# A change to a kernel

A Trainium2 kernel in Tile. Each change is traced through the code before it is run; then its result is given, and at the end why.

## The inputs

From the reference program:

~~~python
D_MODEL = 1024
BATCH = 1
SEQ = 2048
DEPTH = 1
GRID_W = 64
CTX_LEN = 256
N_MIXERS = 3
MIX_SHORTCONV = 0
MIX_HYENA = 1
MIX_ATTN = 2
CONV_W = 3
EPS = 1e-6
HY_ORDER = 2
HY_EMB = 33
HY_BANDS = (HY_EMB - 1) // 2
HY_FILTER_HIDDEN = 64
HY_FAST_DECAY = 0.3
HY_SLOW_DECAY = 1.5
HY_TARGET = 1e-2
HEAD_DIM = 128
N_Q_HEADS = D_MODEL // HEAD_DIM
N_KV_HEADS = 2
Q_PER_KV = N_Q_HEADS // N_KV_HEADS
AXIS_DIM = HEAD_DIM // 2
ROPE_THETA = 10000.0
Q_BLOCK = 128
N_EXPERTS = 16
EC_CAPACITY_FACTOR = 2
D_EXPERT = D_MODEL
kernel_name = "hybrid_conv_hyena_gqa_ec_moe_dit"
_drawn_inputs = setup_inputs
def setup_inputs(seed: int = 0) -> dict:
    key = jax.random.key(seed)
    ks = iter(jax.random.split(key, 40))
    D, F = D_MODEL, D_EXPERT
    nA, nB, nC = (len(_layers_of(k)) for k in range(N_MIXERS))
    QKV = (N_Q_HEADS + 2 * N_KV_HEADS) * HEAD_DIM
    def nrm(shape, s):
        return jax.random.normal(next(ks), shape, jnp.float32) * s
    return {
        "x": nrm((BATCH, SEQ, D), 1.0),
        "c": nrm((BATCH, D), 1.0),
        "ctx": nrm((BATCH, CTX_LEN, D), 1.0),
        "c_ctx": nrm((D,), 1.0),
        "ada_w": nrm((DEPTH, D, 6 * D), 0.5 * D ** -0.5),
        "ada_b": nrm((DEPTH, 6 * D), 0.01),
        "norm_g": 1.0 + nrm((DEPTH, 2, D), 0.02),
        "sc_w_in": nrm((nA, D, 3 * D), D ** -0.5),
        "sc_conv": nrm((nA, CONV_W, D), CONV_W ** -0.5),
        "sc_w_out": nrm((nA, D, D), D ** -0.5),
        "hy_w_in": nrm((nB, D, (HY_ORDER + 1) * D), D ** -0.5),
        "hy_conv": nrm((nB, CONV_W, (HY_ORDER + 1) * D), CONV_W ** -0.5),
        "hy_f_w1": nrm((nB, HY_EMB, HY_FILTER_HIDDEN), HY_EMB ** -0.5),
        "hy_f_b1": nrm((nB, HY_FILTER_HIDDEN), 0.02),
        "hy_f_w2": nrm((nB, HY_FILTER_HIDDEN, HY_FILTER_HIDDEN), HY_FILTER_HIDDEN ** -0.5),
        "hy_f_b2": nrm((nB, HY_FILTER_HIDDEN), 0.02),
        "hy_f_w3": nrm((nB, HY_FILTER_HIDDEN, 2 * HY_ORDER * D), HY_FILTER_HIDDEN ** -0.5),
        "hy_sin_freq": 1.0 + nrm((nB, HY_FILTER_HIDDEN), 0.02),
        "hy_skip": nrm((nB, HY_ORDER, D), 1.0),
        "hy_w_out": nrm((nB, D, D), D ** -0.5),
        "at_w_qkv": nrm((nC, D, QKV), D ** -0.5),
        "at_q_g": 1.0 + nrm((nC, HEAD_DIM), 0.02),
        "at_k_g": 1.0 + nrm((nC, HEAD_DIM), 0.02),
        "at_w_o": nrm((nC, N_Q_HEADS * HEAD_DIM, D), (N_Q_HEADS * HEAD_DIM) ** -0.5),
        "moe_router": nrm((DEPTH, D, N_EXPERTS), D ** -0.5),
        "moe_w_gate": nrm((DEPTH, N_EXPERTS, D, F), D ** -0.5),
        "moe_w_up": nrm((DEPTH, N_EXPERTS, D, F), D ** -0.5),
        "moe_w_down": nrm((DEPTH, N_EXPERTS, F, D), F ** -0.5),
    }
def setup_inputs(seed=0):
    import zlib
    import numpy as np
    out = dict(_drawn_inputs(seed))
    spreads = {}
    factors = {'ada_b': 3.664, 'norm_g': 4.03}
    for name, (base, spread) in spreads.items():
        noise = np.random.default_rng([zlib.crc32(name.encode()), seed]).standard_normal(out[name].shape)
        drawn = base * np.exp(spread * noise) if base else spread * noise
        out[name] = jnp.asarray(drawn.astype(out[name].dtype))
    for name, factor in factors.items():
        out[name] = (out[name] * factor).astype(out[name].dtype)
    return out
~~~

## The kernel

This version passes the check below. Parts that the changes do not touch are left out, as marked.

~~~python
from contextlib import ExitStack
import concourse.bass as bass
import concourse.tile as tile
from concourse import mybir
from concourse._compat import with_exitstack
F32 = mybir.dt.float32
F32R = mybir.dt.float32r
BF = mybir.dt.bfloat16
I32 = mybir.dt.int32
U16 = mybir.dt.uint16
AF = mybir.ActivationFunctionType
ALU = mybir.AluOpType
AX = mybir.AxisListType
PSUM = bass.MemoryType.PSUM
P = 128
D = 1024
L = 2048
E = 16
CAP = 256
KD = D // P
NB = L // P
NQ = 4
QT = L // NQ
EPS = 1e-6
LOW = 14
N_HI = 8
N_LO = 7
NF = 2
FEW = 21
LOW_FEW = 13
N_FEW = (4, 3)
N_DMA = NB - 3
N_FOUR = N_DMA // 4 * 4
N_GROUP = 7
AHEAD = 3, 4
PLAIN = 8
def dram(src, offset, ap):
    return bass.AP(tensor=src.tensor, offset=src.offset + offset, ap=ap)
@with_exitstack
def block_kernel(ctx: ExitStack, tc, x, c, ada_w, ada_b, norm_g, w_in, conv, w_out, router, wg, wu, wd, out):
    nc = tc.nc
    ctx.enter_context(tc.manual_schedule())
    consts = ctx.enter_context(tc.tile_pool(name="consts", bufs=1))
    wpool = ctx.enter_context(tc.tile_pool(name="weights", bufs=1))
    mm = ctx.enter_context(tc.tile_pool(name="mm", bufs=6, space=PSUM))
    tp = ctx.enter_context(tc.tile_pool(name="tp", bufs=2, space=PSUM))
    small = ctx.enter_context(tc.tile_pool(name="small", bufs=2))
    n_raw, n_split = 3, 8
    vscr = tc.dram_tile([P, KD, L], F32, name="vscr")
# ... lines 50 to 56 stand in the diff
    nc.vector.tensor_scalar(identf, jp, 0.0, None, op0=ALU.is_equal)
    ones_f = consts.tile([P, P], F32, name="ones_f")
    nc.vector.memset(ones_f, 1.0)
    spacer = consts.tile([1, 1], F32, name="spacer")
    mhalf = consts.tile([P, 1], F32, name="mhalf")
    nc.gpsimd.memset(mhalf, -0.5)
    def row_cols(name, parts, eng=nc.sync):
        t = consts.tile([P, P], F32, name=name)
        nc.gpsimd.memset(t, 0.0)
        r = 0
        for src, offset, n in parts:
            eng.dma_start(t[r:r + n], dram(src, offset, [[P, n], [1, P]]))
            r += n
        return t, r
    def to_cols(name, t, r):
        pt = tp.tile([P, P], F32, name="prow", tag="tp")
        nc.tensor.transpose(pt, t, identf)
        cols = consts.tile([P, r], F32, name=name)
        nc.vector.tensor_copy(cols, pt[:, 0:r])
        return cols
    c_col = to_cols("c_col", *row_cols("c_row", [(c, 0, 8)]))
    s_col = consts.tile([P, 8], F32, name="s_col")
    nc.scalar.activation(s_col, c_col, AF.Exp, scale=-1.0)
    nc.vector.tensor_scalar(s_col, s_col, 1.0, None, op0=ALU.add)
    nc.vector.reciprocal(s_col, s_col)
    nc.vector.tensor_mul(s_col, s_col, c_col)
    A1 = consts.tile([P, 8], F32, name="A1")
    sh1 = consts.tile([P, 8], F32, name="sh1")
    g2b = consts.tile([P, D], F32, name="g2b")
    affh = consts.tile([P, 2, E, 8], F32, name="aff")
    affq = consts.tile([P, 4, 2, NF, 8], F32, name="affq")
# ... lines 88 to 90 left out
    parts = identf.rearrange("p (b h e) -> p h b e", b=4, h=2)
# ... lines 92 to 94 left out
    def constants(scratch):
        before = consts.tile([P, P], BF, name="before")
        nc.vector.tensor_scalar(before, jp, 0.0, None, op0=ALU.is_gt)
# ... lines 98 to 125 left out
        mult = consts.tile([P, 5], F32, name="mult")
        nc.gpsimd.iota(mult, pattern=[[4, 5]], base=1, channel_multiplier=0, allow_small_or_imprecise_dtypes=True)
        yield
        nc.vector.tensor_scalar(mult, mult, repf, None, op0=ALU.add)
        stepq = consts.tile([P, N_FEW[0] + N_FEW[1], 3], F32, name="stepq")
        biasq = consts.tile([P, N_FEW[0] + N_FEW[1], 2], F32, name="biasq")
        for i in range(N_FEW[0] + N_FEW[1]):
# ... lines 133 to 138 left out
            nc.gpsimd.tensor_scalar(biasq[:, i], mult[:, 3:5], -st, 0.5 * unit, op0=ALU.mult, op1=ALU.add)
# ... lines 140 to 148 left out
        bias = consts.tile([P, N_HI + N_LO, 2], F32, name="bias")
        for i in range(N_HI + N_LO):
# ... lines 151 to 154 left out
            for j in range(2):
                nc.gpsimd.memset(bias[:, i, j:j + 1], 0.5 * (float(1 << LOW) if i < N_HI else 1.0) - (j + 2) * st)
# ... lines 157 to 172 left out
        return before, ones_b, tri, slot_r, step, bias, need, zero1, cnts, aux, same, quick
    pieces, n_load, n_high, n_done = [], 6, 6, 6
    ws_of = {}
    def add_piece(src, offset, ap, shape):
        pieces.append((src, offset, ap, shape))
# ... lines 178 to 182 left out
    def load_piece(i):
        src, offset, ap, shape = pieces[i]
# ... lines 185 to 190 left out
        load_by[0].dma_start(t, dram(src, offset, ap))
        raws[i] = t
    load_end = [6]
    def load_here(t):
        nonlocal n_load
        i = n_load
        src, offset, ap, shape = pieces[i]
        nc.sync.dma_start(t, dram(src, offset, ap))
        raws[i] = t
        extra.append(i)
# ... lines 201 to 214 left out
    def split_low(i, eng=None, part=0, n=1):
# ... lines 216 to 219 left out
        s = slice(part * w, (part + 1) * w)
        (eng or nc.vector).tensor_sub(t[:, 1, ..., s], raw[..., s], t[:, 0, ..., s].bitcast(F32))
        if part == n - 1:
            raws.pop(i)
# ... lines 224 to 227 left out
    def split_to(i, eng=None):
        while n_done <= min(i, len(pieces) - 1):
            split_low(n_done, eng)
# ... lines 231 to 234 left out
    for m, ct in [(0, 0)] * 6 + [x for u in units for x in u]:
        add_piece(w_in, m * D + ct * P, [[3 * D, P], [3 * D * P, KD], [1, P]], [KD, P])
    w_o = [add_piece(w_out, k * P * D, [[D, P], [1, D]], [D]) for k in range(KD)]
    w_moe = {}
    def add_moe(m, e, h):
        for kk in range(KD // 2):
            for mm_ in (m if isinstance(m, tuple) else (m,)):
                w_moe[mm_, e, h, kk] = add_piece((wg, wu, wd)[mm_], (e * D + 2 * kk * P) * D + h * QT,
                                                 [[D, P], [P * D, 2], [1, QT]], [2, QT])
# ... lines 244 to 249 left out
    def rstd_of(src, junk, eng=None):
        ss = small.tile([P, 2], F32, name="ss", tag="ss", bufs=4)
        if eng:
            eng.scalar_tensor_tensor(junk, src, 1.0, src, op0=ALU.mult, op1=ALU.mult, accum_out=ss[:, 0:1])
        else:
            nc.scalar.activation(junk, src, AF.Square, accum_out=ss[:, 0:1])
        nc.gpsimd.tensor_scalar(ss[:, 1:2], ss[:, 0:1], 1.0 / D, EPS, op0=ALU.mult, op1=ALU.add)
# ... lines 257 to 259 left out
    def keys_of(tile_, pS, low):
        n = pS.shape[1]
        part = tile_("part", I32, 2 * n).rearrange("p (h n) -> p h n", h=2)
        nc.vector.tensor_scalar(part[:, 0], pS.bitcast(I32), low, low, op0=ALU.logical_shift_right,
                                op1=ALU.logical_shift_left)
        nc.vector.tensor_scalar(part[:, 1], pS.bitcast(I32), (1 << low) - 1, None, op0=ALU.bitwise_and)
        keys = tile_("keys", F32, 2 * n).rearrange("p (h n) -> p h n", h=2)
        nc.vector.tensor_copy(keys, part)
# ... lines 268 to 276 left out
    def search_few(scratch, keys, work):
# ... lines 278 to 280 left out
        for part in range(2):
            key = keys[:, 0]
            if part:
                nc.vector.scalar_tensor_tensor(key, key, found[0], keys[:, 1], op0=ALU.add, op1=ALU.add)
            unit = 1.0 if part else float(1 << LOW_FEW)
            first_it = part * N_FEW[0]
            neg, nb = zero1, biasq[:, first_it]
            for i in range(N_FEW[part]):
                it, last = first_it + i, i == N_FEW[part] - 1
                st = unit * float(FEW) ** (N_FEW[part] - 1 - i)
                cnt = small_tile("cntq", 2, 5)
                for j in (3, 4, 0, 1, 2):
                    hit = scratch(j, n)
                    if j < 3:
                        nc.vector.scalar_tensor_tensor(hit, key, neg, stepq[:, it, j:j + 1].to_broadcast([P, n]),
                                                       op0=ALU.add, op1=ALU.is_ge, accum_out=cnt[:, j:j + 1])
                    else:
                        with nc.allow_low_precision(reason="integers up to 256"):
                            nc.scalar.activation(hit, key, AF.Sign, bias=nb[:, j - 3:j - 2],
# ... lines 300 to 304 left out
                pc = tp.tile([P, 20], F32, name="pc", tag="tp")
                nc.tensor.matmul(pc, sameq, each.rearrange("p o j -> p (o j)"), start=True, stop=True)
                if not last:
                    nbase = small_tile("nbase", n=2)
                    nc.vector.tensor_scalar(nbase, biasq[:, it + 1], neg, None, op0=ALU.add)
# ... lines 310 to 312 left out
                if not last:
                    nb = small_tile("nb", n=2)
                    nc.vector.scalar_tensor_tensor(nb, hd[:, 20:21].to_broadcast([P, 2]), -st, nbase, op0=ALU.mult,
                                                   op1=ALU.add)
                nn = small_tile("neg", 4)
                nc.vector.tensor_scalar(nn, hd[:, 20:21], -st, neg, op0=ALU.mult, op1=ALU.add)
                neg = nn
            found.append(neg)
        return bits_of(*found)
    def spread(thr, pick_):
        pT = tp.tile([P, P], F32, name="pT", tag="tp")
        nc.tensor.transpose(pT, thr.to_broadcast([P, P]), identf)
# ... lines 325 to 327 left out
    with tc.tile_pool(name="mix", bufs=1) as mix, ExitStack() as ctx_mixd:
        def b4(name, shape=[P, D]):
            return mix.tile(shape, F32, name=name, tag="b4", bufs=4)
        def hl_tile(shape, dt=F32R, name="hl"):
            return mix.tile(shape, dt, name=name, tag="hl", bufs=19)
# ... lines 333 to 340 left out
        def junk_tile():
            return m2("junk", D, BF)
# ... lines 343 to 346 left out
        B11, T1, T2, B21, T3, B22, T4, B12 = range(N_GROUP + 1)
        def load_x(q, b0=0, b1=4):
            xq.setdefault(q, [])
            pair_ = None
            for b in range(b0, b1):
                if q == 1:
                    pair_ = big_tile([P, 2, D], F32, "xt") if b % 2 == 0 else pair_
                    t = pair_[:, b % 2]
                else:
                    t = b4("xt")
                nc.sync.dma_start(t, x[0, q * QT + b * P:q * QT + (b + 1) * P, :])
                xq[q].append(t)
        def norm_x(q, b, eng=None, r=None):
            t = xq[q][b]
            r = r or rstd_of(t, junk_tile())
            if eng is nc.scalar:
# ... lines 363 to 366 left out
        def turn_x(q, k):
            pt = pt_hl[q, k] = tp.tile([P, QT], F32, name="pt", tag="tp")
            for b in range(4):
                nc.tensor.transpose(pt[:, b * P:(b + 1) * P], xq[q][b][:, k * P:(k + 1) * P], identf)
        def scale_x(q, k):
            pt, full = pt_hl.pop((q, k)), m2("full")
            t = hl[q, k] = hl_tile([P, 2, QT])
            nc.scalar.activation(t[:, 0], pt, AF.Identity, scale=A1[:, k:k + 1], bias=sh1[:, k:k + 1])
            nc.scalar.activation(full, pt, AF.Identity, scale=A1[:, k:k + 1], bias=sh1[:, k:k + 1])
# ... lines 376 to 379 left out
        def to_hl(q, k):
            turn_x(q, k)
            pt, j = pt_hl.pop((q, k)), k % 4
            if k < 4:
                fulls[j] = b4("fb", [P, 2, QT])
            full = fulls[j][:, k // 4]
            t = hl[q, k] = hl_tile([P, 2, QT])
            nc.scalar.activation(t[:, 0], pt, AF.Identity, scale=A1[:, k:k + 1], bias=sh1[:, k:k + 1])
            nc.scalar.activation(full, pt, AF.Identity, scale=A1[:, k:k + 1], bias=sh1[:, k:k + 1])
# ... lines 389 to 393 left out
        def load_ada_cols(g):
            k0, n = groups[g]
            ada_t[g] = []
            for r in range(0, KD, 2):
                t = hl_tile([P, 2, 2, n * P], F32)
                ada_t[g].append(t)
                for j in range(2):
                    nc.sync.dma_start(t[:, j], dram(ada_w, (r + j) * P * 6 * D + k0 * P,
                                                    [[6 * D, P], [D, 2], [1, n * P]]))
        def ada_row(g, r):
            return ada_t[g][r // 2][:, r % 2].rearrange("p h c -> p (h c)")
        def ada_cols(g, r0, r1):
            for r in range(r0, r1):
# ... lines 407 to 412 left out
                else:
                    nc.vector.scalar_tensor_tensor(ada_a[g], ada_row(g, r), s_col[:, r:r + 1], ada_a[g],
                                                   op0=ALU.mult, op1=ALU.add)
            if r1 == KD:
                ada_t.pop(g)
        pcols = {}
        def ada_mm(g, v, col):
            n, new = groups[g][1], g not in pcols
            if new:
                pcols[g] = tp.tile([P, 2, n], F32, name="pcol", tag="tp")
# ... lines 423 to 427 left out
        def ada_sum(g):
            ada_mm(g, ada_a.pop(g), ones_f[:, 0:1])
        def ada_fix(g, j):
            k = groups[g][0] + j
            s = slice(k, k + 1)
            nc.scalar.activation(sh1[:, s], pcols[g][:, 0, j:j + 1], AF.Identity, bias=bsh_col[:, s])
            nc.scalar.activation(A1[:, s], pcols[g][:, 1, j:j + 1], AF.Identity, bias=A0[:, s], scale=g0_col[:, s])
            if j == groups[g][1] - 1:
                pcols.pop(g)
        def in_mm(ps, q, W, k):
            t = hl[q, k]
            for m in range(3):
                wh, wl = W(k, m)
                nc.tensor.matmul(ps[m], wh, t[:, 0], start=(k == 0), stop=False)
                nc.tensor.matmul(ps[m], wl, t[:, 0], start=False, stop=False)
            for m in range(3):
                nc.tensor.matmul(ps[m], W(k, m)[0], t[:, 1], start=False, stop=(k == KD - 1))
        def in_out(ps, q, ct):
            pb, pc, pv = ps
            last = q == NQ - 1
            n = QT + 1 if last else QT
            cs = m2("cs")
            nc.scalar.activation(cs, pc, AF.Copy)
            u = m2("u", QT + 3)
            nc.gpsimd.tensor_copy(u[:, 0:2], carry[:, ct, 0:2])
            nc.vector.tensor_mul(u[:, 2:2 + QT], cs, pv)
            if last:
                nc.gpsimd.memset(u[:, QT + 2:QT + 3], 0.0)
            y = m2("y", QT + 1)
            nc.scalar.activation(y[:, 0:n], u[:, 1:1 + n], AF.Copy, scale=cw[1][:, ct:ct + 1])
            nc.vector.scalar_tensor_tensor(y[:, 0:n], u[:, 0:n], cw[0][:, ct:ct + 1], y[:, 0:n],
                                           op0=ALU.mult, op1=ALU.add)
            nc.vector.scalar_tensor_tensor(y[:, 0:n], u[:, 2:2 + n], cw[2][:, ct:ct + 1], y[:, 0:n],
                                           op0=ALU.mult, op1=ALU.add)
            nc.vector.tensor_mul(y[:, 1:n], y[:, 1:n], pb[:, 0:n - 1])
            t0 = q * QT
            if q:
                nc.gpsimd.tensor_mul(y[:, 0:1], y[:, 0:1], carry[:, ct, 2:3])
                nc.gpsimd.dma_start(vscr[:, ct, t0 - 1:t0 - 1 + n], y[:, 0:n])
            else:
                nc.gpsimd.dma_start(vscr[:, ct, 0:n - 1], y[:, 1:n])
# ... lines 469 to 503 stand in the diff
        def W_chan(ct):
            return lambda k, m: tuple(w_pair[m, k // 4][:, j, k % 4, ct * P:(ct + 1) * P] for j in range(2))
        def load_w(g):
            for m in range(3):
                if g == 0:
                    w_raw[m, 0] = wpool.tile([P, 4, 2 * P], F32, name="raw", tag="raw", bufs=n_raw)
                elif g == 2:
                    w_raw[m, 1] = hl_tile([P, 4, 2 * P], F32)
                nc.sync.dma_start(w_raw[m, g // 2][:, 2 * (g % 2):2 * (g % 2) + 2],
                                  dram(w_in, 2 * g * P * 3 * D + m * D, [[3 * D, P], [3 * D * P, 2], [1, 2 * P]]))
        def part_w(g, m):
            return w_pair[m, g // 2], w_raw[m, g // 2], slice(2 * (g % 2), 2 * (g % 2) + 2)
        def high_w(g, ms=range(3)):
            for m in ms:
                if g % 2 == 0:
                    w_pair[m, g // 2] = wpool.tile([P, 2, 4, 2 * P], F32R, name="ws", tag="ws", bufs=n_split)
                t, raw, s = part_w(g, m)
                nc.scalar.activation(t[:, 0, s], raw[:, s], AF.Copy)
        def low_w(g, m):
            t, raw, s = part_w(g, m)
            nc.vector.tensor_sub(t[:, 1, s], raw[:, s], t[:, 0, s].bitcast(F32))
        def wake(n):
            t = mm.tile([P, QT], F32, name="pm", tag="mm")
            for i in range(n):
                nc.tensor.transpose(t[:, 0:P], xq[0][0][:, 0:P], identf)
        def keep(k, full):
            nc.gpsimd.dma_start(fscr[0][(B11, B21)[k // 4], k % 4], full)
        def mm_pair(i, k):
            in_mm(pair[i], 0, W_chan(i), k)
        load_x(0)
# ... lines 534 to 537 left out
        vrow, nr = row_cols("v_row", [(ada_b, 0, 16), (norm_g, 0, 8), (conv, 0, 24)], nc.gpsimd)
        rs = [rstd_of(xq[0][b], junk_tile(), nc.vector if b % 2 else None) for b in range(3)]
        norm_x(0, 0, nc.scalar, rs[0])
        rs.append(rstd_of(xq[0][3], junk_tile(), nc.vector))
# ... lines 542 to 548 left out
        nc.vector.scalar_tensor_tensor(A0, bsc_col, 1.0, g0_col, op0=ALU.add, op1=ALU.mult)
# ... lines 550 to 577 left out
            mm_pair(0, k)
            turn_x(0, k + 1)
            full = scale_x(0, k + 1)
            if more_g:
                ada_cols(g + 1, 1, 5)
            low_x(0, k + 1, full)
            keep(k + 1, full)
            mm_pair(1, k)
            if more_g:
                turn_x(0, k + 2)
                high_w(g + 1)
                ada_cols(g + 1, 5, KD)
            else:
                for b in range(4):
                    norm_x(1, b, None if b % 2 else nc.scalar, rs[b])
            mm_pair(0, k + 1)
            if g < 2:
                load_ada_cols(g + 2)
                load_w(g + 2)
            if g == 1:
                load_x(1)
            if more_g:
                ada_sum(g + 1)
                low_w(g + 1, 0)
            else:
                in_out(pair[0], 0, 0)
                to_hl(1, 0)
            mm_pair(1, k + 1)
        to_hl(1, 1)
        to_hl(1, 2)
# ... lines 608 to 621 stand in the diff
            if t + 1 < KD:
                ada_load(g, t + 1, eng)
        rows_F = {}
        def full_x(q, k, dst):
            pt = pt_hl.pop((q, k))
            nc.scalar.activation(dst, pt, AF.Identity, scale=A1[:, k:k + 1], bias=sh1[:, k:k + 1])
        def save_full(j):
            t = hl_tile([P, 2, QT], F32, "fx")
            for h in range(2):
                turn_x(2, j + 4 * h)
                full_x(2, j + 4 * h, t[:, h])
            for h in range(2):
                nc.gpsimd.dma_start(fscr[1][(B11, B21)[h], j], t[:, h])
        def load_other(ps_, j):
            rows_F[j] = hl_tile([P, 2, QT], F32, "fy")
            for h in range(2):
                nc.sync.dma_start(rows_F[j][:, h], fscr[ps_][(B11, B21)[h], j])
        grp, full_of, big_of = [{}, {}], {}, {}
        def home(ps_, g, j):
            if g in (T1, T2, T3, T4, B12):
                if j % 2 == 0:
                    big_of[ps_, g] = big_tile([P, 2, 2, QT], name="tg")
                t = big_of[ps_, g][:, j % 2]
            else:
                t = hl_tile([P, 2, QT], name="tg")
            grp[ps_][g, j] = t
            return t
        def first_sums(j):
            f, lo = fulls.pop(j), rows_F.pop(j)
            t = tsum[j] = wide("tsum", [P, 2, QT])
# ... lines 652 to 658 left out
        def first_split(j):
            t, t1 = tsum.pop(j), home(0, T1, j)
# ... lines 661 to 664 left out
        def rstd_to(q, b):
            rstds[q, b] = rstd_of(xq[q][b], hl_tile([P, D], BF, "junk"))
        def save_other(j):
            hi = hi_of[j] = hl_tile([P, 2, QT], F32, "fx")
# ... lines 669 to 671 left out
        def save_sums(j):
            lo = lo_of[j] = rows_F.pop(j)
# ... lines 674 to 682 left out
        def save_last(j):
            hi, lo = hi_of.pop(j), lo_of.pop(j)
# ... lines 685 to 688 left out
        def load_full(s):
            if s < len(halves):
                ps_, g, i = halves[s]
                full_of[s] = b4("fu", [P, 2, QT])
                nc.sync.dma_start(full_of[s], fscr[ps_][g, 2 * i:2 * i + 2].rearrange("j p t -> p j t"))
        def split_full(s):
            ps_, g, i = halves[s]
            f = full_of.pop(s)
# ... lines 697 to 711 left out
        def piece_done(i):
            nonlocal n_high, n_done
            raws.pop(i)
# ... lines 715 to 717 left out
        jobs = [(u, i) for u in range(len(units)) for i in range(4 if u == PLAIN else N_GROUP)]
# ... lines 719 to 725 left out
        def make_block(u, i):
            a, b = first_s + 2 * u, first_s + 2 * u + 1
            t = blk[u, i] = hl_tile([P, 2, KD // 2, P], name="sb")
# ... lines 729 to 741 left out
            elif i == 1:
                nc.vector.tensor_sub(raw_half(b, 0), raw_half(b, 0), raw_half(a, 0))
            elif i == 3:
                nc.vector.tensor_sub(raw_half(a, 0), raw_half(b, 1), raw_half(b, 0))
            elif i == 4:
                nc.vector.tensor_sub(raw_half(b, 0), raw_half(a, 1), raw_half(b, 0))
                piece_done(a)
            elif i == 6:
# ... lines 750 to 757 left out
        def at(n, f):
            later.setdefault(n, []).append(f)
# ... lines 760 to 768 left out
        def conv_rest(ps_, ct, c, v):
            n = 2 * QT + ps_
            nc.vector.scalar_tensor_tensor(c[:, 0:n], v[:, 0:n], cw[0][:, ct:ct + 1], c[:, 0:n],
                                           op0=ALU.mult, op1=ALU.add)
            nc.vector.scalar_tensor_tensor(c[:, 0:n], v[:, 2:2 + n], cw[2][:, ct:ct + 1], c[:, 0:n],
                                           op0=ALU.mult, op1=ALU.add)
            if not ps_:
                nc.vector.tensor_copy(carry[:, ct, 0:2], v[:, n:n + 2])
        def conv_gate(ps_, ct, gate):
            n = 2 * QT + ps_
            c = convs.pop(ct)
# ... lines 780 to 786 left out
        def behind_unit(u, n, x, y):
            (m, ct), (_, ct2) = units[u]
            ps_ = int(u > PLAIN)
            if m == 0:
                at(n + 1, lambda: conv_gate(ps_, ct, x))
                at(n + 2, lambda: conv_gate(ps_, ct2, y))
            else:
                convs[ct] = x
                at(n + 1, lambda: conv_start(ps_, ct, x, y))
                at(n + 2, lambda: conv_tap(ps_, ct, x, y))
                at(n + 3, lambda: conv_rest(ps_, ct, x, y))
        q0, q1 = slice(2, 2 + QT), slice(2 + QT, 2 + 2 * QT)
        def unit_step(u, i, st, n):
# ... lines 800 to 803 left out
            product(o, blk.pop((u, i)), [gs[i, j] for j in range(KD // 2)], i in (0, 1, 3), True)
# ... lines 805 to 807 left out
            if i in (0, 1, 2, 4, 6):
                dst = {0: (x, q0), 1: (y, q1), 2: (x, q1), 4: (y, q0), 6: (y, q0)}[i]
                nc.scalar.activation(dst[0][:, dst[1]], o, AF.Copy)
            if i in (3, 4, 5):
                at(n + 1, lambda: nc.vector.tensor_add(*((x[:, q0], x[:, q0], o), (y[:, q1], y[:, q1], y[:, q0]),
                                                         (x[:, q1], x[:, q1], o))[i - 3]))
            elif i == 6:
                behind_unit(u, n, x, y)
        def plain_step(u, i, st, n):
# ... lines 817 to 822 left out
            if i > 3:
                blk.pop((u, i % 4))
            if i % 2:
                dst = st["xy"[i // 2 % 2]]
                nc.scalar.activation(dst[:, q1 if i > 3 else q0], st["o"], AF.Copy)
# ... lines 828 to 853 left out
                        first_split(3)
                        load_full(1)
                        load_full(2)
                        load_full(3)
                else:
                    if k in (4, 5, 7):
                        refill((4, 5, 7).index(k))
                    if k in (4, 6, 7):
                        make_to((4, 6, 7).index(k))
            pend = (ps, 1, ct)
        for k in range(4):
            grp[0][B22, k] = hl[1, k + 4]
        n0, n1 = N_GROUP * PLAIN, N_GROUP * PLAIN + 8
        prog = [(u, i) for u in range(len(units)) for i in range(8 if u == PLAIN else N_GROUP)]
        n_steps = len(prog)
        at(0, lambda: in_out(*pend))
        for n in range(3):
            at(n + 1, lambda s=3 + n: split_full(s))
        for n in range(4):
            at(4, lambda b=n: load_x(2, b, b + 1))
            at(6 + n, lambda b=n: rstd_to(2, b))
            at(8 + n, lambda b=n: norm_x(2, b, None, rstds.pop((2, b))))
            at(13 + n, lambda j=n: save_full(j))
            at(16, lambda b=n: load_x(3, b, b + 1))
            at(18 + n, lambda b=n: rstd_to(3, b))
            at(20 + n, lambda b=n: norm_x(3, b, None, rstds.pop((3, b))))
            at(22 + 4 * n, lambda j=n: load_other(1, j))
            at(24 + 4 * n, lambda j=n: save_other(j))
            at(25 + 4 * n, lambda j=n: save_sums(j))
            at(27 + 4 * n, lambda j=n: save_last(j))
            at(47, lambda s=n: load_full(6 + s))
        for s, n in enumerate((51, 52, 53, 54, 55, 56, 57, 58, 59, 60, 61, 62, 64, 65, 66, 67)):
            at(n, lambda s=s: refill(6 + s))
        ada_at = [n1 + N_GROUP * v + i for v in range(N_GROUP + 4) for i in ((1, 2, 3, 5) if v and v % 3 == 0 else (1, 3, 5))]
        ada_at = [n for n in ada_at if n > n1 + 2]
# ... lines 889 to 895 stand in the diff
            if not made:
                try:
                    next(consts_of)
                except StopIteration as e:
                    made.append(e.value)
        for n in range(4, 44):
            at(n, some_constants)
        def router_in():
            nc.sync.dma_start(rt, dram(router, 0, [[E, P], [E * P, KD], [1, E]]))
        def router_split():
            nc.scalar.activation(rts[:, :, 0], rt, AF.Copy)
            nc.vector.tensor_sub(rts[:, :, 1], rt, rts[:, :, 0].bitcast(F32))
            for t in made[0][8]:
                nc.vector.tensor_copy(t, made[0][7].to_broadcast([P, 4]))
        at(44, router_in)
        at(48, router_split)
        bc = {}
        def out_load(tb):
            vb_of[tb] = hl_tile([P, KD, P], F32)
            nc.sync.dma_start(vb_of[tb], vscr[:, :, tb * P:(tb + 1) * P])
        def out_split(tb):
            vb = vb_of.pop(tb)
            vh = hl_tile([P, KD, P])
            vl = hl_tile([P, KD, P])
            nc.scalar.activation(vh, vb, AF.Copy)
            nc.vector.tensor_sub(vl, vb, vh.bitcast(F32))
            vs_of[tb] = vh, vl
        vb_of, vs_of = {}, {}
        W_LOADS, W_SPLITS = (3, 2), {3: 0, 1: 2, 0: 3}
        for n, (u, i) in enumerate(prog):
            if i == 0:
                st = {}
            if n < n0:
                make_to(min(n + AHEAD[0], n0 + 3))
            elif n < n1:
                make_to(max(n0 + 3, n - 1))
            else:
                make_to(n - 4 + AHEAD[1])
            for f in later.pop(n, []):
                f()
# ... lines 936 to 943 stand in the diff
            if left in W_LOADS:
                load_here(hl_tile([P, D], F32, "wr"))
            if left in W_SPLITS:
                split_to(w_o[W_SPLITS[left]])
            if left == 1:
                out_split(0)
                out_load(1)
        before, ones_b, tri, slot_r, step, bias, need, zero1, cnts, aux, same, quick = made[0]
        g1b, A2b, sh2b = bc[2], bc[4], bc[3]
        split_to(w_o[5])
        for n in sorted(later):
            for f in later[n]:
                f()
        chan.close()
        mixd = ctx_mixd.enter_context(tc.tile_pool(name="mixd", bufs=1, reuse_waits="tile"))
        def m2(name, n=QT, dt=F32):
            return mixd.tile([P, n], dt, name=name, tag="m2", bufs=5)
        n_xt = [0]
        def b4(name, shape=[P, D]):
            n_xt[0] += name == "xt"
            if name == "xt" and n_xt[0] % 3:
                return mixd.tile(shape, F32, name=name, tag="xt", bufs=2)
            return hl_tile(shape, F32, name)
        junk = mixd.tile([P, D], BF, name="junk")
        xt_of, u_of, ps_of, pl_of, hT_, ex_of, ss_of, r_of, pt_of = ({} for _ in range(9))
        def half(h):
            return slice(h * QT, (h + 1) * QT)
        def out_load_x(tb):
            xt_of[tb] = b4("xt")
            nc.sync.dma_start(xt_of[tb], x[0, tb * P:(tb + 1) * P, :])
# ... lines 974 to 984 left out
        def out_res(tb, h, soon=None):
            if h == 0:
                u_of[tb] = b4("u")
                ss_of[tb] = small.tile([P, 4], F32, name="ss", tag="ss", bufs=4)
            xt, u, ss, s = xt_of[tb], u_of[tb], ss_of[tb], half(h)
            if soon:
# ... lines 991 to 994 left out
                nc.vector.tensor_mul(gA, ps_of[tb][h], g1b[:, s])
# ... lines 996 to 998 left out
            nc.vector.tensor_mul(u[:, s], ps_of[tb][h], g1b[:, s])
            nc.vector.tensor_add(xt[:, s], u[:, s], xt[:, s])
            nc.scalar.activation(junk[:, s], xt[:, s], AF.Square, accum_out=ss[:, h:h + 1])
            nc.vector.tensor_mul(u[:, s], xt[:, s], A2b[:, s])
        def out_rms(tb):
            ss = ss_of.pop(tb)
            nc.gpsimd.tensor_add(ss[:, 2:3], ss[:, 0:1], ss[:, 1:2])
            nc.gpsimd.tensor_scalar(ss[:, 3:4], ss[:, 2:3], 1.0 / D, EPS, op0=ALU.mult, op1=ALU.add)
# ... lines 1007 to 1013 left out
        def halves_out(tb, u, hs=slice(0, 2)):
            if hs.start == 0:
                uh_of[tb] = hl_tile([P, 2, D], U16)
            uh = uh_of[tb]
            nc.scalar.activation(uh[:, hs], u.bitcast(U16).rearrange("p (d h) -> p h d", h=2)[:, hs], AF.Copy)
            if hs.stop == 2:
                nc.sync.dma_start(hhalf[tb * P:(tb + 1) * P], uh)
                if tb < N_DMA:
                    tr_of[tb] = hl_tile([P, 2 * KD, P], U16)
                    nc.sync.dma_start_transpose(tr_of[tb], uh.rearrange("p h d -> p (h d)"))
        tr_of = {}
        def router_join(tb):
            tr = tr_of.pop(tb).rearrange("p (h k) t -> p h (k t)", h=2)
            full = hl_tile([P, KD, P], F32)
# ... lines 1028 to 1030 left out
            hi, lo = hT_[tb] = hl_tile([P, KD, P]), hl_tile([P, KD, P])
# ... lines 1032 to 1037 left out
        def out_h2(tb):
            xt, u = xt_of.pop(tb), u_of.pop(tb)
            for s in (half(0), half(1)):
                nc.vector.scalar_tensor_tensor(u[:, s], u[:, s], r_of[tb][0], sh2b[:, s], op0=ALU.mult, op1=ALU.add)
# ... lines 1042 to 1044 left out
        def router_t_high(tb, g):
            u = u_of[tb]
            if g == 0:
                hT_[tb] = hl_tile([P, KD, P]), hl_tile([P, KD, P])
            pt = pt_of[tb, g] = tp.tile([P, 4, P], F32, name="pt", tag="tp")
            for j in range(4):
                nc.tensor.transpose(pt[:, j], u[:, (4 * g + j) * P:(4 * g + j + 1) * P], identf)
            nc.scalar.activation(hT_[tb][0][:, 4 * g:4 * g + 4], pt, AF.Copy)
        def router_t_low(tb, g):
            s = slice(4 * g, 4 * g + 4)
            nc.vector.tensor_sub(hT_[tb][1][:, s], pt_of.pop((tb, g)), hT_[tb][0][:, s].bitcast(F32))
# ... lines 1056 to 1058 left out
        def router_mm(tb, k0=0, k1=KD):
            if k0 == 0:
                pl_of[tb] = tp.tile([2 * E, P], F32, name="plt", tag="tp")
            pt = pl_of[tb]
            hh, hl_ = hT_[tb]
            for k in range(k0, k1):
                w = rts[:, k].rearrange("p j e -> p (j e)")
                nc.tensor.matmul(pt, w, hh[:, k], start=(k == 0), stop=False)
                nc.tensor.matmul(pt, w, hl_[:, k], start=False, stop=(k == KD - 1))
            if k1 == KD:
# ... lines 1069 to 1072 left out
                nc.scalar.activation(pl_of[tb], pt, AF.Copy)
        lt_of = []
        def router_four(b0):
            pl = tp.tile([P, 4, E], F32, name="pl", tag="tp")
# ... lines 1077 to 1082 left out
            nc.vector.tensor_reduce(sm[:, 0:4], pl, axis=AX.X, op=ALU.max)
            nc.vector.tensor_sub(lg, pl, each(sm[:, 0:4]))
            nc.scalar.activation(ex, lg, AF.Exp)
            nc.vector.tensor_reduce(sm[:, 4:8], ex, axis=AX.X, op=ALU.add)
# ... lines 1087 to 1096 left out
        def router_sum(tb):
            pl = tp.tile([P, E], F32, name="pl", tag="tp")
            nc.tensor.matmul(pl, pl_of[tb], fold[0:2 * E, 0], start=True, stop=True)
            pl_of[tb] = pl
        def router_sm(tb):
            pl = pl_of.pop(tb)
            sm = small.tile([P, 3], F32, name="sm", tag="sm", bufs=4)
            lg = small.tile([P, E], F32, name="lg", tag="lg", bufs=2)
            r = r_of.pop(tb)[1]
# ... lines 1106 to 1109 left out
            nc.vector.tensor_reduce(sm[:, 0:1], lg, axis=AX.X, op=ALU.min)
            ex = small.tile([P, E], F32, name="ex", tag="ex", bufs=4)
            nc.scalar.activation(ex, lg, AF.Exp, bias=sm[:, 0:1], scale=-1.0, accum_out=sm[:, 1:2])
# ... lines 1113 to 1118 left out
        def router_gate(tb):
            a, ex = affh[:, tb // 8, :, tb % 8], ex_of.pop(tb)
# ... lines 1121 to 1125 left out
        def shift_logits():
            st = b4("st")
            for g in range(2):
                pt = tp.tile([P, 4, P], F32, name="pt", tag="tp")
                for j in range(4):
                    nc.tensor.transpose(pt[:, j], sh2b[:, (4 * g + j) * P:(4 * g + j + 1) * P], identf)
                nc.scalar.activation(st[:, half(g)], pt.rearrange("p j t -> p (j t)"), AF.Copy)
            pl = tp.tile([P, E], F32, name="pl", tag="tp")
# ... lines 1134 to 1170 left out
        for tb in range(NB - 1):
# ... lines 1172 to 1174 left out
            for k in range(KD):
# ... lines 1176 to 1179 left out
                elif k == 3:
                    shift_logits()
                elif k == 5:
# ... lines 1183 to 1188 left out
        for k in range(KD):
# ... lines 1190 to 1195 left out
            if k == 4:
                gA, xA = m2("gA"), m2("xA")
                nc.vector.tensor_mul(gA, g1b[:, half(1)], A2b[:, half(1)])
                nc.vector.tensor_mul(xA, xt_of[tb][:, half(1)], A2b[:, half(1)])
# ... lines 1200 to 1209 left out
        pS = tp.tile([P, P], F32, name="pS", tag="tp")
        nc.tensor.transpose(pS, affq.rearrange("p j h e c -> p (j h e c)"), identf)
        first = w_moe[0, 0, 0, 0]
        def spare(it):
            if it < 4:
                s = slice(it * CAP, (it + 1) * CAP)
                nc.vector.scalar_tensor_tensor(u[:, s], u[:, s], r, sh2b[:, s], op0=ALU.mult, op1=ALU.add)
# ... lines 1217 to 1227 left out
    def search(key, base, unit, n):
        neg, nb = zero1, bias[:, base]
        for i in range(n):
            st = unit * 4.0 ** (n - 1 - i)
            cnt = cnts[i % 2]
            for j in range(3):
                hit = route.tile([P, CAP], BF, name="hit", tag="hit", bufs=3)
                if j == 0:
                    nc.vector.scalar_tensor_tensor(hit, key, neg, step[:, base + i:base + i + 1].to_broadcast([P, CAP]),
                                                   op0=ALU.add, op1=ALU.is_ge, accum_out=cnt[:, 0:1])
                else:
                    with nc.allow_low_precision(reason="integers up to 256"):
                        nc.scalar.activation(hit, key, AF.Sign, bias=nb[:, j - 1:j], accum_out=cnt[:, j:j + 1])
            if i + 1 < n:
                nbase = small_tile("nbase2", n=2)
                nc.vector.tensor_scalar(nbase, bias[:, base + i + 1], neg, None, op0=ALU.add)
            yield
            pc = tp.tile([P, 4], F32, name="pc", tag="tp")
# ... lines 1246 to 1250 left out
            nc.vector.tensor_scalar(nn, hd[:, 3:4], -st, neg, op0=ALU.mult, op1=ALU.add)
            if i + 1 < n:
                nb = small_tile("nb2", n=2)
                nc.vector.scalar_tensor_tensor(nb, hd[:, 3:4].to_broadcast([P, 2]), -st, nbase, op0=ALU.mult,
                                               op1=ALU.add)
# ... lines 1256 to 1258 left out
    def slots(e0, n, T, name):
# ... lines 1260 to 1268 left out
        rows = min(4, n) * 2 * NB
        cols = [ge[:, 4 * g:4 * g + min(4, n)].rearrange("p e m b -> p (e m b)") for g in range(max(1, n // 4))]
        pcount = tp.tile([rows, len(cols)], F32, name="pcount", tag="tp")
        for g, t in enumerate(cols):
            nc.tensor.matmul(pcount[:, g:g + 1], t, ones_b, start=(g == 0), stop=True, skip_group_check=True)
        count = route.tile([rows, len(cols)], BF, name="count" + name, bufs=1)
# ... lines 1275 to 1277 left out
        prefix = tp.tile([P, n, 2, NB], F32, name="prefix", tag="tp")
        for g, t in enumerate(cols):
            o = prefix[:, 4 * g:4 * g + min(4, n)].rearrange("p e m b -> p (e m b)")
            nc.tensor.matmul(o, before, t, start=(g == 0), stop=False, skip_group_check=True)
            nc.tensor.matmul(o, count[:, g:g + 1].to_broadcast([rows, P]), tri[0:rows, 0:rows], start=False, stop=True,
# ... lines 1283 to 1285 left out
        nc.vector.scalar_tensor_tensor(slot, slot, float(2 * L), place[:, :, 0], op0=ALU.mult, op1=ALU.add)
# ... lines 1287 to 1292 left out
        nc.vector.scalar_tensor_tensor(row, mask[:, :, :, 1], float(-P), slot, op0=ALU.mult, op1=ALU.add)
# ... lines 1294 to 1298 left out
    def search_all():
        pS = tp.tile([P, 2, P], F32, name="pS", tag="tp")
        for h in range(2):
            nc.tensor.transpose(pS[:, h], affh[:, h].rearrange("p e c -> p (e c)"), identf)
        keys = keys_of(lambda name, dt, n: route.tile([P, n], dt, name=name, bufs=1), pS.rearrange("p h t -> p (h t)"), LOW)
        t_hi = yield from search(keys[:, 0], 0, float(1 << LOW), N_HI)
        nc.vector.scalar_tensor_tensor(keys[:, 0], keys[:, 0], t_hi, keys[:, 1], op0=ALU.add, op1=ALU.add)
# ... lines 1306 to 1310 left out
    moe = ctx.enter_context(tc.tile_pool(name="moe", bufs=1, reuse_waits="tile"))
# ... lines 1312 to 1324 left out
    def pick(e):
        oh, ax = oh_of.pop(e)
        pi = tp.tile([P, 2, 5], F32, name="pi", tag="tp")
# ... lines 1328 to 1332 left out
        nc.vector.scalar_tensor_tensor(idx, pk[:, :, 1], float(P), pk[:, :, 0], op0=ALU.mult, op1=ALU.add)
        xs_of[e] = []
        for s in range(2):
            if e:
                xs, src = moe.tile([P, 2 * D], U16, name="xs", tag="xs", bufs=2), hhalf.rearrange("t h d -> t (h d)")
            else:
                xs, src = moe.tile([P, D], F32, name="xs", tag="xs", bufs=2), hscr
            nc.gpsimd.indirect_dma_start(
                out=xs, out_offset=None, in_=src,
                in_offset=bass.IndirectOffsetOnAxis(ap=idx[:, s:s + 1], axis=0))
            xs_of[e].append(xs)
# ... lines 1344 to 1347 left out
    def fetch(e, i, bank=None):
# ... lines 1349 to 1352 left out
        pt = (bank or tp).tile([P, 4, P], F32, name="pt", tag="mm" if bank else "tp")
        for j in range(4):
            nc.tensor.transpose(pt[:, j], xs[:, (4 * g + j) * P:(4 * g + j + 1) * P], identf)
        d = (slice(None), slice(4 * g, 4 * g + 4), slice(s * P, (s + 1) * P))
        nc.scalar.activation(xT[:, 0][d], pt, AF.Copy)
        nc.vector.tensor_sub(xT[:, 1][d], pt, xT[:, 0][d].bitcast(F32))
# ... lines 1359 to 1364 left out
    def join(e, s):
        tr = tr_of.pop((e, s)).rearrange("p (h k) t -> p h (k t)", h=2)
# ... lines 1367 to 1409 left out
    def index_parts(parts):
        ixs = small_tile("tbits", n=3, dt=I32)
        for i, (s, c0, n) in enumerate(parts):
            ix = ix_of[s, c0] = ixs[:, i:i + 1]
            nc.vector.tensor_scalar(ix, idx_of[E - 1][:, s:s + 1], float(D // n), float(c0 // n), op0=ALU.mult,
                                    op1=ALU.add)
    def scatter_part(s, c0, n):
# ... lines 1417 to 1419 left out
        st = nc.gpsimd.indirect_dma_start(
            out=out.rearrange("b t (c d) -> (b t c) d", d=n), out_offset=bass.IndirectOffsetOnAxis(ap=ix, axis=0),
            in_=ot_of[E - 1][s][:, c0:c0 + n], in_offset=None, compute_op=ALU.add)
        for b in parts_of_last:
            tc.declare_no_dep(st.ins, b.ins, reason="an expert's rows are distinct")
        parts_of_last.append(st)
    def last_down(ps, product):
        ots = ot_of[E - 1]
        def finish(s, o, c0, n):
            nc.vector.scalar_tensor_tensor(ots[s][:, c0:c0 + n], o, gate_of[E - 1][:, s:s + 1], g2b[:, c0:c0 + n],
# ... lines 1430 to 1444 left out
    def down(e, dh, between=lambda kk: None):
# ... lines 1446 to 1462 left out
        if dh == 0:
            ot_of[e] = [moe.tile([P, D], F32, name="ot", tag="ot", bufs=3) for _ in range(2)]
        ots = ot_of[e]
        c0 = slice(dh * H, (dh + 1) * H)
        for s in range(2):
            nc.vector.scalar_tensor_tensor(ots[s][:, c0], ps[s], gate_of[e][:, s:s + 1], g2b[:, c0],
# ... lines 1469 to 1474 left out
        if dh == 1:
            for s in range(2):
                if s:
                    nc.gpsimd.memset(spacer, 0.0)
                st = nc.gpsimd.indirect_dma_start(
                    out=out_rows, out_offset=bass.IndirectOffsetOnAxis(ap=idx_of[e][:, s:s + 1], axis=0),
                    in_=ots[s], in_offset=None, compute_op=ALU.add)
                if s == 0:
                    scat[e] = st
                else:
                    tc.declare_no_dep(st.ins, scat[e].ins, reason="an expert's rows are distinct")
# ... lines 1486 to 1493 left out
    warm = tp.tile([P, QT], F32, name="warm", tag="tp")
# ... lines 1495 to 1531 left out
_INS = ["x", "c", "ada_w", "ada_b", "norm_g", "sc_w_in", "sc_conv", "sc_w_out", "moe_router",
        "moe_w_gate", "moe_w_up", "moe_w_down"]
def kernel(**inputs):
# ... lines 1535 to 1539 left out
    for name in _INS:
        a = np.ascontiguousarray(inputs[name])
        arrays[f"in_{name}_dram"] = a
        args.append(nc.dram_tensor(f"in_{name}_dram", a.shape, mybir.dt.from_np(a.dtype), kind="ExternalInput").ap())
    args.append(nc.dram_tensor("out_0_dram", (1, L, D), F32, kind="ExternalOutput").ap())
# ... lines 1545 to 1548 left out
~~~

## The check

Each version is built for the chip and then run in the instruction-level simulator with its race detector on. The run must end, and the outputs must be finite and agree with the reference within bounds. A version can fail by a data race, a semaphore race, a deadlock, NaN or inf, wrong values, a read of memory that it has not written, or a refusal by the build. The simulator fills memory that was never written with NaN and refuses most reads of bytes that still belong to an earlier tile. Tile gives a tile its slot at its first write; tiles of one tag take their slots in the order in which the code first writes them, while other ready work may be reordered; a deadlock over slots is found when the kernel is built. The race detector takes semaphore waits and drains, with what follows from them, as order. Queue order serves between TensorE's matmuls and transposes, except in the row-tile case below; on another engine it does not order a compute instruction's write after an earlier compute instruction's read, whatever the distance. It also counts as data races, when nothing orders them, two engines on one PSUM bank and 32-partition quadrant, reads included; two matmuls from different row tiles of one tiling mode into one bank and quadrant; and two Pool instructions in which different Q7 cores both read or both write the same 16 partitions, the cores being counted from each operand's start partition. A wait on an engine's compute instruction covers its earlier compute instructions. Most reads of SBUF or PSUM bytes last written under another tensor's name are refused, padding included.

## Change 1, to the kernel above

~~~diff
--- before.py
+++ after.py
@@ -50,7 +50,7 @@
     hscr = tc.dram_tile([L, D], F32, name="hscr")
     hhalf = tc.dram_tile([L, 2, D], U16, name="hhalf")
     fscr = [tc.dram_tile([N_GROUP + 1, KD // 2, P, QT], F32, name=f"fscr{i}") for i in range(2)]
-    rows = tc.dram_tile([3, D], F32, name="rows")
+    rows = tc.dram_tile([4, D], F32, name="rows")
     jp = consts.tile([P, P], I32, name="jp")
     nc.gpsimd.iota(jp, pattern=[[1, P]], base=0, channel_multiplier=-1)
     identf = consts.tile([P, P], F32, name="identf")
@@ -469,35 +469,45 @@
             if not last:
                 nc.gpsimd.tensor_copy(carry[:, ct, 0:2], u[:, QT:QT + 2])
                 nc.vector.tensor_copy(carry[:, ct, 2:3], pb[:, QT - 1:QT])
-        def bcast_load(dst, src, off, eng=nc.sync):
-            eng.dma_start(dst, dram(src, off, [[0, P], [1, D]]))
-        ada_acc, ada_in, ada_dst, ada_g = {}, {}, {}, []
+        ada_acc, ada_in = {}, {}
+        BL = 32
         def ada_load(g, k, eng=nc.sync):
             ada_in[g, k] = b4("aw")
             eng.dma_start(ada_in[g, k], ada_w[0, k * P:(k + 1) * P, g * D:(g + 1) * D])
-        def ada_add(g, k, dst=None):
+        def ada_add(g, k):
             t = ada_in.pop((g, k))
-            if dst is None:
-                if k == 0:
-                    ada_dst[g] = g2b if g == 5 else b4("dst")
-                dst = ada_dst[g]
             if k == 0:
                 ada_acc[g] = b4("acc")
-            if k == 0:
                 nc.vector.tensor_scalar(ada_acc[g], t, s_col[:, 0:1], None, op0=ALU.mult)
             else:
                 nc.vector.scalar_tensor_tensor(ada_acc[g], t, s_col[:, k:k + 1], ada_acc[g], op0=ALU.mult, op1=ALU.add)
-            if k == 0:
-                bcast_load(dst, ada_b, g * D)
-        def ada_end(g, dst):
-            for h in range(2):
-                pt = tp.tile([P, QT], F32, name="pt", tag="tp")
-                nc.tensor.matmul(pt, ones_f, ada_acc[g][:, h * QT:(h + 1) * QT], start=True, stop=True)
-                nc.vector.tensor_add(dst[:, h * QT:(h + 1) * QT], pt, dst[:, h * QT:(h + 1) * QT])
-            if g == 4:
-                nc.vector.scalar_tensor_tensor(dst, dst, 1.0, ada_g.pop(), op0=ALU.add, op1=ALU.mult)
-            if g < 5:
-                nc.gpsimd.dma_start(rows[g - 2:g - 1], dst[0:1])
+        def ada_end(g, i):
+            if i == 0:
+                ada_acc[g, "w"] = hl_tile([P, 5 * BL], F32, "aw")
+            part, fold4, res, bias, gain = (ada_acc[g, "w"][:, BL * j:BL * (j + 1)] for j in range(5))
+            def blocks(t, offset):
+                return dram(t, offset, [[1, BL], [BL, BL]])
+            if i == 0:
+                t = ada_acc[g, "t"] = b4("dst")
+                nc.vector.transpose(t, ada_acc.pop(g))
+                nc.gpsimd.tensor_add(fold4, identf[:, 0:BL], identf[:, BL:2 * BL])
+                for j in (2, 3):
+                    nc.gpsimd.tensor_add(fold4, fold4, identf[:, BL * j:BL * (j + 1)])
+            elif i == 1:
+                t = ada_acc.pop((g, "t"))
+                nc.vector.tensor_reduce(part, t.rearrange("p (b c) -> p b c", c=BL), axis=AX.X, op=ALU.add)
+                nc.sync.dma_start(bias[0:BL], blocks(ada_b, g * D))
+                if g == 4:
+                    nc.sync.dma_start(gain[0:BL], blocks(norm_g, D))
+            elif i == 2:
+                pt = tp.tile([BL, BL], F32, name="pt", tag="tp")
+                nc.tensor.matmul(pt, fold4, part, start=True, stop=True)
+                nc.vector.tensor_add(res[0:BL], pt, bias[0:BL])
+                if g == 4:
+                    nc.vector.scalar_tensor_tensor(res[0:BL], res[0:BL], 1.0, gain[0:BL], op0=ALU.add, op1=ALU.mult)
+            else:
+                nc.sync.dma_start(bass.AP(tensor=rows.tensor, offset=rows.offset + (g - 2) * D, ap=[[1, BL], [BL, BL]]),
+                                  res[0:BL])
         def new_banks():
             return [mm.tile([P, QT], F32, name="pm", tag="mm") for _ in range(3)]
         w_pair, w_raw = {}, {}
@@ -608,14 +618,13 @@
         load_end[0] = len(pieces)
         load_to(n_done + n_raw - 1)
         pend = (pair[1], 0, 1)
-        def ada_step(g, t):
+        def ada_step(g, t, n):
             if t == KD + 1:
-                ada_end(g, ada_dst[g])
+                ada_end(g, 0)
+                for i, later_by in ((1, 2), (2, 4), (3, 5)):
+                    at(n + later_by, lambda i=i: ada_end(g, i))
             if 0 < t <= KD:
                 ada_add(g, t - 1)
-            if (g, t) == (4, KD):
-                ada_g.append(b4("gt"))
-                bcast_load(ada_g[0], norm_g, D, nc.gpsimd)
             eng = nc.gpsimd
             if t == 0:
                 ada_load(g, 0, eng)
@@ -889,7 +898,7 @@
         for t in range(4 * KD + 2):
             for i, g in enumerate((5, 3, 2, 4)):
                 if 0 <= t - KD * i < KD + 2:
-                    at(ada_at[t], lambda g=g, t=t - KD * i: ada_step(g, t))
+                    at(ada_at[t], lambda g=g, t=t - KD * i, n=ada_at[t]: ada_step(g, t, n))
         made = []
         consts_of = constants(lambda name, n: hl_tile([P, n], F32, name))
         def some_constants():
@@ -936,8 +945,8 @@
             (plain_step if u == PLAIN else unit_step)(u, i, st, n)
             left = n_steps - 1 - n
             if left == 5:
-                for g, name in ((2, "g1b"), (4, "A2b"), (3, "sh2b")):
-                    bc[g] = b4(name)
+                for g, name in ((2, "g1b"), (4, "A2b"), (3, "sh2b"), (5, "")):
+                    bc[g] = b4(name) if name else g2b
                     nc.gpsimd.dma_start(bc[g], bass.AP(tensor=rows.tensor, offset=rows.offset + (g - 2) * D, ap=[[0, P], [1, D]]))
             if left == 4:
                 out_load(0)
~~~

### Trace

**Step 1. The hunks in order.**
- `rows` grows from `[3, D]` to `[4, D]` in DRAM.
- `bcast_load`, `ada_dst` and `ada_g` go, and `BL = 32` comes. `ada_add` loses `dst`. `ada_end(g, i)` becomes four stages. It uses one `hl` tile `[P, 160]` F32 (tag `hl`, 19 slots), one `b4` tile (4 slots) and one `tp` bank `[32, 32]`. Its DMAs go on `nc.sync`.
- `ada_step` takes `n` and queues stages 1, 2 and 3 at n+2, n+4 and n+5. The `gt` tile is gone.
- The lambda binds `n=ada_at[t]`.
- At `left == 5` a fourth broadcast load fills `g2b` from row 3.

**Step 2. The algebra of the fold.** Does block transpose, reduce and matmul give the column sums? `nc.vector.transpose(t, ada_acc.pop(g))` works on 32x32 blocks, and the Trainium skill (VectorE, the three transpose paths) says that each is transposed independently. So t[32a+i, 32b+j] = acc[32a+j, 32b+i]. The reduce over `c` gives part[32a+i, b] = sum over j of acc[32a+j, 32b+i]. `fold4` is the sum of four 32-column slices of `identf`, so fold4[p, m] = 1 where p mod 32 = m. The matmul has K = 128, M = 32, N = 32: pt[i, b] = sum over a of part[32a+i, b], the sum of column 32b+i over all 128 partitions. The old `ones_f` product formed the same sum, up to fp32 rounding.

**Step 3. Bias, gain and store indices.** `blocks(t, offset)` is `[[1, 32], [32, 32]]`: partition i, element b reads offset + i + 32b, matching pt[i, b]. The last is 31 + 992 = 1023. The bias offset is `g * D` in `ada_b`. The gain offset is `D` in `norm_g`, the same second row as before. For g = 4 the result is (res + 1) * gain, as before. The store puts res[i, b] at (g-2)*D + i + 32b. For g = 5 the offset is 3*D and the last element is 4095, inside `[4, D]`. The load back uses the same `(g - 2) * D`, so layouts agree.

**Step 4. Is every byte written before its read?** In the `hl` tile, `fold4` (columns 32:64) is written on 128 partitions in stage 0, and `part` (0:32) on 128 partitions in stage 1. `bias` (96:128) and `gain` (128:160) are loaded only on partitions 0:32 and read only there. `res` is written and stored on 0:32. The matmul reads only `fold4` and `part`, so no stale partition enters it. `pt` is read whole, all 32x32 of it.

**Step 5. Do the stages run before the broadcast?** n0 = 56 and n1 = 64. `ada_at` filtered to n > 66 starts 67, 69, 72, 74, 76, 79, 81, 83, 86, 87. With 4*KD+2 = 34 values of t, the ends occur at t = 9, 17, 25, 33, which are n = 87, 104, 121 and 137. The last value comes from v = 10: 135, 137, 139, with 137 at index 33. The range of v implies 12 units after the plain one, so n_steps = 64 + 84 = 148. For g = 4, stages 1, 2 and 3 fall at 139, 141 and 142. `left == 5` is n = 147 - 5 = 142. Is the store behind the load? `for f in later.pop(n, [])` runs at the head of step 142, and the broadcast is issued after that step's product. The store is therefore traced first, with no step to spare. Store and load name `rows.tensor` with overlapping ranges, so Tile derives the wait although they sit on sync and gpsimd queues.

**Step 6. Does adding to `later` while running it lose entries?** `later.pop(n)` detaches the list, and new keys are at least n+2. Nothing is appended to a finished step; `at` exists by the time `ada_step` is called.

**Step 7. `b4` slots.** At t = 8, `ada_acc[5]`, aw(3,0) and aw(3,1) are live. At t = 9, `dst` makes four; the transpose then frees the old acc. g = 3 takes its acc in that slot, and its first multiply frees aw(3,0) for aw(3,2). Live: acc, aw1, aw2, dst. At t = 10 (n = 88) aw1 frees before aw3 loads. Stage 1 at 89 frees `dst`. For g = 2 and g = 4 the handover is the same: n = 104/106 against later ends. At n = 142 acc and `dst` of g = 4 are gone, so the three `b4(name)` tiles fit; the fourth entry takes `g2b`.

**Step 8. `hl` slots.** Could the new tile be the twentieth? `home` puts B11, B21 and B22 of the second pass in `hl`: 12 tiles. `make_to(n - 4 + AHEAD[1])` keeps about five blocks, n to n+4. That is 17, and the ada tile makes 18 of 19. Two ada tiles never overlap, since the ends are at least 16 steps apart and each lives 5. At n = 143 a block has been popped when `out_load(0)` comes, and the ada tile's last accessor was traced at 142. The bodies of `make_to` and some users are left out, so one slot of margin is what the printed lines give.

**Step 9. PSUM.** `pt` from `tp` is written by one matmul and read by one VectorE add in the same stage, so it holds no slot beyond that. With K = 128 it uses all row groups, so it is no second small row tile. The start flag is set. The add takes one PSUM input and one SBUF input, which is legal, and all its operands start at partition 0.

**Step 10. Pool instructions.** The three `gpsimd.tensor_add` calls read `identf` and `fold4` on all 128 partitions from partition 0. Each Q7 core meets only its own 16 partitions. The in-place chain is ordered by Tile. No PSUM operand is involved.

**Step 11. Is the strided DMA legal?** Its DRAM last dimension steps 32 elements. The Trainium skill (DMA rules) says that such a dimension lowers to one descriptor per element. That is 1024 in all over 16 engines, far below 65,535. No element is named twice, and the SBUF side steps partitions only in dim 0. Whether the builder demands a permission for this pattern is not stated; this stays a residual risk.

**Step 12. `g2b` and removed names.** Formerly VectorE wrote `g2b`; now the DMA at n = 142 does, on all 128 partitions. The printed readers are in `last_down` and `down`, long after. `ada_g`, `ada_dst` and `bcast_load` have no printed use left; omitted lines cannot be checked.

**Step 13. Weighing.** No printed line leads to a failure. The riskiest access is the broadcast read of row 2 at n = 142 against its store in the same step, closed by `for f in later.pop(n, [])` preceding the `left == 5` block. Lesser risks are an `hl` slot cycle and a refusal of the element-strided DMA. The forecast is that the version will pass.

Verdict before the run: it passes the check (chance of passing: 82 in 100).

### Result

The version passed the check. It also gave the right result on a Trainium2 chip.

## Why change 1 passed

A near version produced NaN or inf:

~~~text
NonfiniteError: rows_79 has 131072 nan elements, 100%
~~~

From that version to this one:

~~~diff
--- before.py
+++ after.py
@@ -619,7 +619,9 @@
         load_to(n_done + n_raw - 1)
         pend = (pair[1], 0, 1)
-        def ada_step(g, t):
-            if t > KD:
-                ada_end(g, t - KD - 1)
+        def ada_step(g, t, n):
+            if t == KD + 1:
+                ada_end(g, 0)
+                for i, later_by in ((1, 2), (2, 4), (3, 5)):
+                    at(n + later_by, lambda i=i: ada_end(g, i))
             if 0 < t <= KD:
                 ada_add(g, t - 1)
@@ -892,10 +894,10 @@
         for s, n in enumerate((51, 52, 53, 54, 55, 56, 57, 58, 59, 60, 61, 62, 64, 65, 66, 67)):
             at(n, lambda s=s: refill(6 + s))
-        ada_at = [n1 + N_GROUP * v + i for v in range(N_GROUP + 5) for i in ((1, 2, 3, 5) if v and v % 3 == 0 else (1, 3, 5))]
+        ada_at = [n1 + N_GROUP * v + i for v in range(N_GROUP + 4) for i in ((1, 2, 3, 5) if v and v % 3 == 0 else (1, 3, 5))]
         ada_at = [n for n in ada_at if n > n1 + 2]
-        for t in range(4 * KD + 5):
+        for t in range(4 * KD + 2):
             for i, g in enumerate((5, 3, 2, 4)):
-                if 0 <= t - KD * i < KD + 5:
-                    at(ada_at[t], lambda g=g, t=t - KD * i: ada_step(g, t))
+                if 0 <= t - KD * i < KD + 2:
+                    at(ada_at[t], lambda g=g, t=t - KD * i, n=ada_at[t]: ada_step(g, t, n))
         made = []
         consts_of = constants(lambda name, n: hl_tile([P, n], F32, name))
~~~

The tightest place is `rows` row 2 (g = 4). `left == 5` is n = 142, with 64 + 12*7 = 148 steps, and there `nc.gpsimd.dma_start(bc[g], ...)` broadcasts the rows.

With `for i, later_by in ((1, 2), (2, 4), (3, 5))`, `ada_end(4, 0)` runs at `ada_at[33]` = 137 and the other stages at 139, 141 and 142. `for f in later.pop(n, [])` runs at the head of step 142, so the store is written before the load. Tile tracks the read after the write and makes the load wait, although the two use different queues.

The near version took one `ada_at` entry per stage through `ada_end(g, t - KD - 1)`. For g = 4 those entries are 33 to 36: n = 137, 139, 142 and 144. The store was thus written two steps after the load. Tile orders accesses as the code writes them, so the load got no wait on that store and read an unwritten row.

The message fits: 131072 = 128 * 1024, one row broadcast to 128 partitions, all NaN. It names `rows_79` but not the row. For g = 5, 3 and 2 all stages come before 142 (the last at 128), so row 2 is the only row not yet stored when the loads are traced. The deciding rule, a dependency only on writes already traced, follows from Tile's tracking; the order comes from the code.

The trace in hindsight. The forecast was right. Step 5 decided it: the store at 142 precedes the broadcast "with no step to spare", which is exactly what the near version breaks. One inference there is false: "The range of v implies 12 units"; `range(N_GROUP + 4)` has 11 values. The 12 is nevertheless right. With k units after the plain one the load is traced at step 58 + 7k; the pass needs it at 142 or later, the near version's NaN needs it before the store at 144, and only k = 12 gives both. The unit list is left out, so that count was a guess. Step 12's "Formerly VectorE wrote `g2b`" is incomplete: the old `bcast_load` first filled `g2b` with the bias by DMA, and VectorE then added to it. Step 8 rested on left-out bodies of `make_to`; the build settles its slot doubt. The pass also settles step 11's doubt about the element-strided DMA, which the builder accepts, and step 12's about leftover uses of removed names. The chip run was right too.

To carry over. When work is split into stages scheduled by step number, compute the step of the last item's final write and compare it with the step in which the read is traced; a read traced first gets no wait.
